# A change to a kernel

A Trainium2 kernel in Tile for eight cores. Each change is traced through the code before it is run; then its result is given, and at the end why.

## The inputs

From the reference program:

~~~python
D_MODEL = 1024
BATCH = 1
SEQ = 256
DEPTH = 1
MOBA_HEAD_DIM = 64
MOBA_HEADS = (D_MODEL // 2) // MOBA_HEAD_DIM
MOBA_WIDTH = MOBA_HEADS * MOBA_HEAD_DIM
MOBA_BLOCK = 256
MOBA_TOPK = 3
Q_BLOCK = 128
GLA_HEADS = 4
GLA_VAL_DIM = (D_MODEL // 2) // GLA_HEADS
GLA_KEY_DIM = GLA_VAL_DIM // 2
GLA_VWIDTH = GLA_HEADS * GLA_VAL_DIM
GLA_KWIDTH = GLA_HEADS * GLA_KEY_DIM
GLA_GATE_RANK = 16
GLA_GATE_TAU = 16.0
GLA_CHUNK = 64
MIX_WIDTH = MOBA_WIDTH + GLA_VWIDTH
IN_COLS = 3 * MOBA_WIDTH + 2 * GLA_KWIDTH + 2 * GLA_VWIDTH + GLA_GATE_RANK
D_FF = 256 * ((8 * D_MODEL // 3 + 255) // 256)
CONV_WIDTH = 3
ROPE_THETA = 10000.0
EPS = 1e-6
kernel_name = "hymba_moba_gla_convglu"
_drawn_inputs = setup_float32
def setup_float32(seed: int = 0) -> dict:
    key = jax.random.key(0)
    ks = jax.random.split(key, 16)
    f32 = jnp.float32
    D, L = D_MODEL, DEPTH
    nrm = lambda k, shape, fan: jax.random.normal(k, shape, f32) * (fan ** -0.5)
    return {
        "x": jax.random.normal(ks[0], (BATCH, SEQ, D), f32),
        "attn_norm_g": 1.0 + 0.02 * jax.random.normal(ks[1], (L, D), f32),
        "w_in": nrm(ks[2], (L, D, IN_COLS), D),
        "w_gate_up": nrm(ks[3], (L, GLA_GATE_RANK, GLA_KWIDTH), GLA_GATE_RANK),
        "b_gate": 0.1 * jax.random.normal(ks[4], (L, GLA_KWIDTH), f32),
        "gla_norm_g": 1.0 + 0.02 * jax.random.normal(ks[5], (L, GLA_HEADS, GLA_VAL_DIM), f32),
        "w_out": nrm(ks[6], (L, MIX_WIDTH, D), MIX_WIDTH),
        "ffn_norm_g": 1.0 + 0.02 * jax.random.normal(ks[7], (L, D), f32),
        "w_ffn_up": nrm(ks[8], (L, D, 2 * D_FF), D),
        "conv_w": nrm(ks[9], (L, CONV_WIDTH, 2 * D_FF), CONV_WIDTH),
        "conv_b": 0.02 * jax.random.normal(ks[10], (L, 2 * D_FF), f32),
        "w_ffn_down": nrm(ks[11], (L, D_FF, D), D_FF),
        "final_norm_g": 1.0 + 0.02 * jax.random.normal(ks[12], (D,), f32),
    }
def setup_float32(seed=0):
    import zlib
    import numpy as np
    out = dict(_drawn_inputs(seed))
    spreads = {}
    factors = {'attn_norm_g': 2.83,
     'b_gate': 3.184,
     'gla_norm_g': 6.462,
     'ffn_norm_g': 4.105,
     'conv_b': 4.192,
     'final_norm_g': 2.892}
    for name, (base, spread) in spreads.items():
        noise = np.random.default_rng([zlib.crc32(name.encode()), seed]).standard_normal(out[name].shape)
        drawn = base * np.exp(spread * noise) if base else spread * noise
        out[name] = __import__('jax').numpy.asarray(drawn.astype(out[name].dtype))
    for name, factor in factors.items():
        out[name] = (out[name] * factor).astype(out[name].dtype)
    return out
def setup_inputs():
    return {k: jnp.asarray(v).astype(jnp.bfloat16) for k, v in setup_float32(0).items()}
~~~

## The kernel

This version passes the check below.

~~~python
import contextlib
import numpy as np
import ml_dtypes
import concourse.bass as bass
from concourse import mybir
BF = mybir.dt.bfloat16
F32 = mybir.dt.float32
AF = mybir.ActivationFunctionType
OP = mybir.AluOpType
AX = mybir.AxisListType
RG = [list(range(8))]
S = 256
EPS = 1e-6
FT = [(0, 128), (128, 128), (256, 96)]
def input_shard_spec():
    ax = ("core_a", "core_b", "hbm")
    return {"w_out": (None, None, ax), "w_ffn_down": (None, ax, None)}
def _consts():
    bf = ml_dtypes.bfloat16
    p = np.arange(128)[:, None]
    n = np.arange(128)[None, :]
    dup = (p % 64 == n % 64).astype(np.float32)
    pos = np.arange(S, dtype=np.float64)[None, :]
    d = np.arange(128)[:, None] % 64
    inv = 1.0 / (10000.0 ** ((d % 32) / 32.0))
    ang = pos * inv
    cs = np.where(p < 64, np.cos(ang), np.where(d < 32, -np.sin(ang), np.sin(ang)))
    sel = [(4 * (p % 16) + q == np.arange(64)[None, :]).astype(np.float32) for q in range(4)]
    k = np.arange(64)
    blk = np.where(k[:, None] // 4 == k[None, :] // 4, 1.0 / 1024, 0.0).astype(np.float32)
    return (np.concatenate([dup, cs], 1).astype(bf),
            np.concatenate(sel, 1).astype(bf), blk)
def kernel(tc, ins, outs):
    nc = tc.nc
    dcs_np, sel_np, blk_np = _consts()
    dcs_d = nc.inline_tensor(dcs_np, name="c_dcs")
    sel_d = nc.inline_tensor(sel_np, name="c_sel")
    blk_d = nc.inline_tensor(blk_np, name="c_blk")
    pe, ve, ac, gp, sy = nc.tensor, nc.vector, nc.scalar, nc.gpsimd, nc.sync
    w_in = ins["w_in"][0].rearrange("(k p) c -> p k c", p=128)
    x_d = ins["x"][0]
    ET = mybir.EngineType
    with tc.sbuf_pool(name="sb", bufs=1) as P, tc.psum_pool(name="ps", bufs=1) as Q, \
            tc.manual_schedule(engines={ET.PE, ET.Activation, ET.DVE, ET.SP}), contextlib.ExitStack() as stack:
        def sb(shape, dt, name):
            return P.tile(shape, dt, name=name)
        def ps(shape, dt, name, bank):
            return Q.tile(shape, dt, name=name, tag=f"b{bank}")
        xin = [sb([128, 1024], BF, f"x{i}") for i in range(2)]
        prm = sb([8, 128], BF, "prm")
        dcs = sb([128, 384], BF, "dcs")
        wA = sb([128, 8, 16], BF, "wA")
        wB = sb([128, 8, 2, 64], BF, "wB")
        wD = sb([128, 8, 2, 128], BF, "wD")
        wC = sb([128, 8, 4, 64], BF, "wC")
        gup = sb([17, 64], BF, "gup")
        gB = sb([128, 64], BF, "gB")
        sy.dma_start(out=xin[0][:], in_=x_d[0:128, :])
        pid = sy.partition_id()
        o64 = pid * 64
        hh = pid // 2
        oth = (hh * 4 + 1 - pid) * 64
        ac.dma_start(out=prm[:], in_=ins["attn_norm_g"][0].rearrange("(k p) -> k p", p=128))
        ac.dma_start(out=xin[1][:], in_=x_d[128:256, :])
        ac.preload_act_table_set("natural_log_exp_and_others")
        sy.dma_start(out=wA[:], in_=w_in[:, :, 3072:3088])
        sy.dma_start(out=wB[:, :, 0, :], in_=w_in[:, :, bass.ds(hh * 64 + 1536, 64)])
        sy.dma_start(out=wB[:, :, 1, :], in_=w_in[:, :, bass.ds(hh * 64 + 1792, 64)])
        sy.dma_start(out=gup[0:16, :], in_=ins["w_gate_up"][0][:, bass.ds(hh * 64, 64)])
        sy.dma_start(out=gup[16:17, :], in_=ins["b_gate"][:, bass.ds(hh * 64, 64)])
        sy.dma_start(out=wD[:, :, 1, 0:64], in_=w_in[:, :, bass.ds(o64 + 512, 64)])
        sy.dma_start(out=dcs[:], in_=dcs_d[:])
        sy.dma_start(out=wD[:, :, 0, 0:64], in_=w_in[:, :, bass.ds(o64, 64)])
        sy.dma_start(out=wC[:, :, 0, :], in_=w_in[:, :, bass.ds(o64 + 2560, 64)])
        sy.dma_start(out=wC[:, :, 1, :], in_=w_in[:, :, bass.ds(o64 + 2048, 64)])
        sy.dma_start(out=wC[:, :, 2, :], in_=w_in[:, :, bass.ds(oth + 2048, 64)])
        sy.dma_start(out=wC[:, :, 3, :], in_=w_in[:, :, bass.ds(o64 + 1024, 64)])
        gcol = sb([128, 1], BF, "gcol")
        sy.dma_start(out=gB[:], in_=ins["gla_norm_g"].rearrange("o h d -> o (h d)")[0, bass.ds(o64, 64)].partition_broadcast(128))
        wO = sb([128, 8, 128], BF, "wO")
        wo_d = ins["w_out"][0].rearrange("(s r q) d -> s q r d", s=2, q=64)
        for s in range(2):
            sy.dma_start(out=wO[s * 64:(s + 1) * 64], in_=wo_d[s])
        sy.dma_start(out=gcol[:], in_=ins["ffn_norm_g"].rearrange("o d -> d o")[bass.ds(pid * 128, 128), :])
        cvr = sb([8, 352], BF, "cvr")
        sy.dma_start(out=cvr[0:6, :], in_=ins["conv_w"][0].rearrange("j (h c) -> (j h) c", h=2)[:, bass.ds(pid * 352, 352)])
        sy.dma_start(out=cvr[6:8, :], in_=ins["conv_b"].rearrange("o (h c) -> (o h) c", h=2)[:, bass.ds(pid * 352, 352)])
        wU = [sb([128, 4, 2, 352], BF, f"wU{k}") for k in range(2)]
        wu_d = ins["w_ffn_up"][0].rearrange("(k p) (h c) -> p k h c", p=128, h=2)
        def load_up(k, h):
            sy.dma_start(out=wU[k][:, :, h, :], in_=wu_d[:, k * 4:k * 4 + 4, h, bass.ds(pid * 352, 352)])
        load_up(0, 0)
        load_up(0, 1)
        load_up(1, 0)
        load_up(1, 1)
        wF = sb([128, 3, 1024], BF, "wF")
        wf_d = ins["w_ffn_down"][0]
        sel = sb([128, 256], BF, "sel")
        blk = sb([64, 64], F32, "blk")
        fg = sb([64, 256], BF, "fg")
        dup, cs = dcs[:, 0:128], dcs[:, 128:384]
        one = sb([128, 128], BF, "one")
        ve.memset(one[:], 1.0)
        wrm = sb([128, 512], BF, "wrm")
        ve.memset(wrm[:], 0.0)
        eps = sb([128, 1], F32, "eps")
        ve.memset(eps[:], EPS)
        inv1k = sb([128, 1], BF, "inv1k")
        ve.memset(inv1k[:], 1.0 / 1024)
        lr = sb([17, 256], BF, "lr")
        ve.memset(lr[:], 1.0)
        c18 = sb([128, 192], BF, "c18")
        ve.memset(c18[:], 0.125)
        ident = sb([128, 128], BF, "ident")
        U = sb([128, 128], BF, "U")
        Bm = sb([128, 128], BF, "Bm")
        Dm = sb([128, 128], BF, "Dm")
        mneg = sb([128, 128], BF, "mneg")
        kh = sb([128, 4, 256], BF, "kh")
        msk = sb([128, 2, 192], BF, "msk")
        hs = [sb([128, 2, 258], BF, f"hs{t}") for t in range(3)]
        xz = [sb([128, 8, 16, 4], BF, f"xz{a}") for a in range(2)]
        xsl = sb([128, 2, 128], BF, "xsl")
        cR = sb([128, 256], F32, "cR")
        R = sb([128, 256], F32, "R")
        gp.affine_select(ident[:], one[:], [[1, 128]], OP.is_equal, 0.0, base=0, channel_multiplier=-1)
        gp.affine_select(U[:], one[:], [[1, 128]], OP.is_ge, 0.0, base=0, channel_multiplier=-1)
        gp.affine_select(Bm[:], one[:], [[32, 4], [0, 32]], OP.is_ge, 0.0, base=15, channel_multiplier=-1)
        gp.tensor_tensor(Dm[:], U[:], Bm[:], OP.subtract)
        gp.affine_select(mneg[:], wrm[:, 0:128], [[-1, 128]], OP.is_ge, -1e30, base=0, channel_multiplier=1)
        for h in range(4):
            ve.memset(kh[:, h], 0.0)
        gp.tensor_copy(wD[:, :, 1, 64:96], wD[:, :, 1, 32:64])
        gp.tensor_copy(wD[:, :, 1, 96:128], wD[:, :, 1, 0:32])
        gp.tensor_copy(wD[:, :, 0, 64:96], wD[:, :, 0, 32:64])
        gp.tensor_copy(wD[:, :, 0, 96:128], wD[:, :, 0, 0:32])
        for r in range(2):
            gp.affine_select(msk[:, r, 0:128], c18[:, 0:128], [[64, 4], [1, 32]], OP.is_ge, 0.0, base=32 * r,
                             channel_multiplier=-1)
            gp.affine_select(msk[:, r, 128:192], c18[:, 0:64], [[64, 2], [1, 32]], OP.is_ge, 0.0, base=32 * r,
                             channel_multiplier=-1)
        def warm(n, bank):
            w = ps([128, 512], F32, f"wm{nc.next_id()}", bank)
            for _ in range(n):
                pe.matmul(w[:], lhsT=wrm[:, 0:128], rhs=wrm[:], start=True, stop=True)
        warm(5, 5)
        ss = sb([128, 2], F32, "ss")
        rs = sb([128, 2], F32, "rs")
        junk = sb([128, 1024], BF, "junk")
        xT = sb([128, 8, 256], BF, "xT")
        gat = sb([128, 8], F32, "gat")
        pg = ps([128, 8], BF, "pg", 7)
        pxT = [[ps([128, 4, 128], BF, f"pxT{i}{b}", ((0, 1), (3, 4))[i][b]) for b in range(2)] for i in range(2)]
        def tr(i, k):
            pe.transpose(pxT[i][k // 4][:, k % 4, :], xin[i][:, k * 128:(k + 1) * 128], ident[:])
        def ev(i, b):
            ve.tensor_tensor(xT[:, 4 * b:4 * b + 4, i * 128:(i + 1) * 128], pxT[i][b][:],
                             gat[:, 4 * b:4 * b + 4].unsqueeze(2).to_broadcast([128, 4, 128]), OP.mult)
        pe.transpose(pg[:], prm[0:8, :], ident[0:8, 0:8])
        ve.tensor_copy(gat[:], pg[:])
        for i in range(2):
            for k in range(8):
                tr(i, k)
            ac.activation(junk[:], xin[i][:], AF.Square, accum_out=ss[:, i:i + 1])
        ev(0, 0)
        ev(0, 1)
        ev(1, 0)
        ev(1, 1)
        lms = sb([128, 2], F32, "lms")
        nrs = sb([128, 2], F32, "nrs")
        ac.activation(lms[:], ss[:], AF.Ln, bias=eps[:], scale=1.0 / 1024)
        ac.activation(rs[:], lms[:], AF.Exp, scale=-0.5)
        rdg = sb([128, 2, 128], BF, "rdg")
        R_p = ps([128, 256], F32, "R_p", 7)
        for i in range(2):
            ac.activation(rdg[:, i, :], ident[:], AF.Copy, scale=rs[:, i:i + 1])
        lz = ps([16, 256], F32, "lz", 2)
        def lzm(i, ks):
            for k in ks:
                pe.matmul(lz[:, i * 128:(i + 1) * 128], lhsT=wA[:, k, :], rhs=xT[:, k, i * 128:(i + 1) * 128],
                          start=(k == 0), stop=(k == 7))
        lzm(0, range(8))
        lzm(1, range(4))
        for i in range(2):
            pe.matmul(R_p[:, i * 128:(i + 1) * 128], lhsT=one[:], rhs=rdg[:, i, :], start=True, stop=True)
        lzm(1, range(4, 8))
        ac.copy(R[:], R_p[:])
        ve.tensor_tensor(lr[0:16, :], lz[:], R[0:16, :], OP.mult)
        qk = [ps([128, 256], F32, f"qk{s}", (2, 4)[s]) for s in range(2)]
        def proj(s, ks):
            for k in ks:
                pe.matmul(qk[s][:], lhsT=wD[:, k, s, :], rhs=xT[:, k, :], start=(k == 0), stop=(k == 7))
        gqk = ps([128, 256], F32, "gqk", 3)
        def gproj(ks):
            for k in ks:
                pe.matmul(gqk[:], lhsT=wB[:, k].rearrange("p s c -> p (s c)"), rhs=xT[:, k, :], start=(k == 0), stop=(k == 7))
        za = sb([128, 2, 64], F32, "za")
        q2 = sb([128, 256], BF, "q2")
        k2 = sb([128, 256], BF, "k2")
        kr = sb([128, 256], BF, "kr")
        ls = sb([128, 2, 2, 64], BF, "ls")
        gqs = sb([128, 256], BF, "gqs")
        rf = sb([128, 4], F32, "rf")
        qx = sb([128, 256], BF, "qx")
        kx = sb([128, 4, 256], BF, "kx")
        qh = sb([128, 256], BF, "qh")
        mx = sb([128, 2], F32, "mx")
        sm = sb([128, 2], F32, "sm")
        pr = sb([128, 384], BF, "pr")
        vn = sb([128, 2, 192], BF, "vn")
        ex = sb([128, 2, 64], F32, "ex")
        gs = sb([128, 2, 64], F32, "gs")
        AT = sb([128, 6, 2, 32], BF, "AT")
        ATf = AT[:].rearrange("p j r t -> p (j r t)")
        osq = sb([128, 2, 128], BF, "osq")
        ors = sb([128, 2], F32, "ors")
        yn = sb([128, 2, 128], BF, "yn")
        yT = sb([128, 256], BF, "yT")
        pt = sb([128, 384], BF, "pt")
        hv = [slice(i * 128, (i + 1) * 128) for i in range(2)]
        gproj(range(5))
        zn = ps([128, 2, 64], F32, "zn", 7)
        for i in range(2):
            pe.matmul(zn[:, i, :], lhsT=lr[:, i * 128:(i + 1) * 128], rhs=gup[:], start=True, stop=True)
        gproj(range(5, 8))
        ve.tensor_tensor(cR[:], cs, R[:], OP.mult)
        ac.activation(za[:], zn[:], AF.Abs)
        ac.activation(za[:], za[:], AF.Exp, scale=-1.0)
        ac.activation(za[:], za[:], AF.Ln, bias=1.0)
        ve.tensor_tensor(gqs[:], gqk[:], R[:], OP.mult)
        ve.tensor_scalar(nrs[:], rs[:], -1.0, None, OP.mult)
        ve.tensor_scalar(lms[:], lms[:], -0.5, None, OP.mult)
        proj(1, range(5))
        gd = [ps([128, 256], F32, f"gd{s}", (0, 6)[s]) for s in range(2)]
        for s in (0, 1):
            hs_ = slice(64 * s, 64 * s + 64)
            pe.matmul(gd[s][:], lhsT=dup[hs_, :], rhs=gqs[hs_, :], start=True, stop=True)
        proj(1, range(5, 8))
        for i in range(2):
            ve.scalar_tensor_tensor(ls[:, i], zn[:, i].unsqueeze(1).to_broadcast([128, 2, 64]), 0.0,
                                    za[:, i].unsqueeze(1).to_broadcast([128, 2, 64]), OP.min, OP.subtract)
        ve.tensor_tensor(k2[:], qk[1][:], cR[:], OP.mult)
        proj(0, range(3))
        G = ps([128, 2, 256], F32, "G", 1)
        l0, l1 = [ls[:, i].rearrange("p c d -> p (c d)") for i in range(2)]
        pe.matmul(G[:, 0, 0:128], lhsT=l0, rhs=U[:], start=True, stop=True)
        pe.matmul(G[:, 0, 128:256], lhsT=l0, rhs=one[:], start=True, stop=False)
        pe.matmul(G[:, 0, 128:256], lhsT=l1, rhs=U[:], start=False, stop=True)
        pe.matmul(G[:, 1, 0:128], lhsT=l0, rhs=Dm[:], start=True, stop=True)
        pe.matmul(G[:, 1, 128:256], lhsT=l1, rhs=Dm[:], start=True, stop=True)
        proj(0, range(3, 6))
        kd = ps([128, 256], F32, "kd", 5)
        pe.matmul(kd[:], lhsT=dup, rhs=k2[:], start=True, stop=True)
        proj(0, range(6, 8))
        G4 = G[:, 0].rearrange("p (j r t) -> p j r t", j=4, r=2)
        for r in range(2):
            lo = slice(64 * r, 64 * r + 64)
            ac.activation(rf[lo, :], G4[lo, :, r, 15], AF.Copy, scale=1.0 / 16)
        ac.activation(qx[:], G[:, 1], AF.Exp, scale=1.0 / 16)
        def kexp(j):
            n = 64 * (j + 1)
            ac.activation(kx[:, j, 0:n], G[:, 0, 0:n], AF.Exp, bias=rf[:, j:j + 1], scale=-1.0 / 16)
        def khat(j):
            n = 64 * (j + 1)
            ve.tensor_tensor(kh[:, j, 0:n], gd[1][:, 0:n], kx[:, j, 0:n], OP.mult)
        sc = [ps([128, 128 * (i + 1)], F32, f"sc{i}", (4, 2)[i]) for i in range(2)]
        def smax(i):
            ve.tensor_reduce(mx[:, i:i + 1], sc[i][:], AX.X, OP.max)
            ve.tensor_scalar(mx[:, i:i + 1], mx[:, i:i + 1], -0.125, None, OP.mult)
        def sexp(i):
            ac.activation(pr[:, 128 * i:128 * (2 * i + 1)], sc[i][:], AF.Exp, bias=mx[:, i:i + 1], scale=0.125,
                          accum_out=sm[:, i:i + 1])
        vr_p = [ps([128, 256], F32, f"vr_p{i}", (7, 0)[i]) for i in range(2)]
        def vproj(i, ks=range(8)):
            for k in ks:
                pe.matmul(vr_p[i][:], lhsT=xT[:, k, i * 128:(i + 1) * 128],
                          rhs=wC[:, k].rearrange("p s c -> p (s c)"), start=(k == 0), stop=(k == 7))
        pA = [ps([128, 192], F32, f"pA{r}", (3, 5)[r]) for r in range(2)]
        def gscore(jc):
            for j, c in jc:
                for r in range(2):
                    lo = slice(64 * r, 64 * r + 64)
                    b = 2 * j + r
                    pe.matmul(pA[r][:, c * 32:(c + 1) * 32], lhsT=kh[lo, j, 128 * (c // 4):128 * (c // 4) + 128],
                              rhs=qh[lo, b * 32:(b + 1) * 32], start=True, stop=True)
        def amask(c0, c1):
            for r in range(2):
                ve.tensor_tensor(AT[:, c0:c1, r, :], pA[r][:, c0 * 32:c1 * 32].rearrange("p (j t) -> p j t", t=32),
                                 msk[:, r, c0 * 32:c1 * 32].rearrange("p (j t) -> p j t", t=32), OP.mult)
        def gateexp(i):
            ac.activation(ex[:, i], vr_p[i][:, 0:64], AF.Exp, scale=nrs[:, i:i + 1])
        def gates(i):
            ve.tensor_tensor(gs[:, i], vr_p[i][:, 0:64], gB[:], OP.mult)
        def vals(i):
            ac.activation(vn[:, i], vr_p[i][:, 64:256], AF.Copy, scale=rs[:, i:i + 1])
        def sig(i):
            ac.activation(ex[:, i], ex[:, i], AF.Ln, bias=1.0)
            ac.activation(ex[:, i], ex[:, i], AF.Exp, scale=-1.0)
            gp.tensor_tensor(gs[:, i], gs[:, i], ex[:, i], OP.mult)
        oy = [ps([128, 192], F32, f"oy{i}", (1, 2)[i]) for i in range(2)]
        def onorm(i):
            ac.activation(osq[:, i], oy[i][:, 0:128], AF.Square, accum_out=ors[:, i:i + 1])
            ac.activation(ors[:, i:i + 1], ors[:, i:i + 1], AF.Ln, bias=eps[:], scale=1.0 / 128)
            ac.activation(ors[:, i:i + 1], ors[:, i:i + 1], AF.Exp, bias=lms[:, i:i + 1], scale=-0.5)
        def ynat(i):
            ve.scalar_tensor_tensor(yn[:, i, 64:128], oy[i][:, 0:64], ors[:, i:i + 1], gs[:, i], OP.mult, OP.mult)
        def ymoba(i):
            ve.tensor_scalar(yn[:, i, 0:64], oy[i][:, 128:192], sm[:, i:i + 1], None, OP.mult)
        kexp(0)
        kexp(1)
        ac.copy(kr[:], kd[:])
        ve.tensor_tensor(qh[:], gd[0][:], qx[:], OP.mult)
        khat(0)
        khat(1)
        ve.tensor_tensor(q2[:], qk[0][:], cR[:], OP.mult)
        kexp(2)
        kexp(3)
        vproj(0)
        vals(0)
        gates(0)
        gscore(((0, 0), (1, 1)))
        pe.matmul(sc[0][:], lhsT=ident[:], rhs=mneg[:], start=True, stop=False)
        pe.matmul(sc[0][:], lhsT=q2[:, 0:128], rhs=kr[:, 0:128], start=False, stop=True)
        pe.matmul(sc[1][:, 128:256], lhsT=ident[:], rhs=mneg[:], start=True, stop=False)
        pe.matmul(sc[1][:, 128:256], lhsT=q2[:, 128:256], rhs=kr[:, 128:256], start=False, stop=True)
        pe.matmul(sc[1][:, 0:128], lhsT=q2[:, 128:256], rhs=kr[:, 0:128], start=True, stop=True)
        amask(0, 2)
        khat(2)
        smax(0)
        gateexp(0)
        vproj(1, range(4))
        sexp(0)
        pe.matmul(oy[0][:, 0:128], lhsT=ATf[:, 0:128], rhs=vn[:, 0, 0:128], start=True, stop=True)
        vproj(1, range(4, 8))
        khat(3)
        vals(1)
        gates(1)
        smax(1)
        sig(0)
        gscore(((2, 2), (2, 4), (3, 3), (3, 5)))
        pt_p = ps([128, 384], BF, "pt_p", 4)
        pe.transpose(pt_p[:, 0:128], pr[:, 0:128], ident[:])
        onorm(0)
        ve.tensor_copy(pt[:, 0:128], pt_p[:, 0:128])
        sexp(1)
        amask(2, 6)
        pe.matmul(oy[0][:, 128:192], lhsT=pt[:, 0:128], rhs=vn[:, 0, 128:192], start=True, stop=True)
        gateexp(1)
        ve.reciprocal(sm[:], sm[:])
        ymoba(0)
        ynat(0)
        yTp = ps([128, 256], BF, "yTp", 6)
        pe.transpose(yTp[:, hv[0]], yn[:, 0], ident[:])
        for b in (1, 2):
            pe.transpose(pt_p[:, b * 128:(b + 1) * 128], pr[:, b * 128:(b + 1) * 128], ident[:])
        pe.matmul(oy[1][:, 0:128], lhsT=ATf[:, 128:256], rhs=vn[:, 0, 0:128], start=True, stop=False)
        pe.matmul(oy[1][:, 0:128], lhsT=ATf[:, 256:384], rhs=vn[:, 1, 0:128], start=False, stop=True)
        ve.tensor_copy(yT[:, hv[0]], yTp[:, hv[0]])
        ve.tensor_copy(pt[:, 128:384], pt_p[:, 128:384])
        onorm(1)
        sig(1)
        warm(2, 7)
        pe.matmul(oy[1][:, 128:192], lhsT=pt[:, 128:256], rhs=vn[:, 0, 128:192], start=True, stop=False)
        pe.matmul(oy[1][:, 128:192], lhsT=pt[:, 256:384], rhs=vn[:, 1, 128:192], start=False, stop=True)
        ymoba(1)
        ynat(1)
        pe.transpose(yTp[:, hv[1]], yn[:, 1], ident[:])
        ve.tensor_copy(yT[:, hv[1]], yTp[:, hv[1]])
        gpid = gp.partition_id()
        for i in range(2):
            gp.tensor_copy(xsl[:, i, :], xin[i][:, bass.ds(gpid * 128, 128)])
        for t in range(3):
            gp.memset(hs[t][:, :, 0:2], 0.0)
        for a in range(2):
            gp.memset(xz[a][:], 0.0)
        gcf = sb([128, 1], F32, "gcf")
        Y = sb([128, 8, 256], BF, "Y")
        X1 = sb([128, 8, 256], BF, "X1")
        SS = sb([128, 8, 2], F32, "SS")
        xr = sb([128, 8, 32], BF, "xr")
        drs = [sb([128, 1024], BF, f"drecv{a}") for a in range(2)]
        FGs = [sb([64, 8, 256], BF, f"FG{a}") for a in range(2)]
        cc = stack.enter_context(tc.collective(
            replica_groups=RG, shared_outs=[t[:] for t in (Y, X1, SS, xr, *drs, *FGs)], sems=10))
        def send(i, out, in_, **kw):
            n = cc.remote_dma_broadcast_einops(out, in_, remote_sem=cc.sems[i], **kw)
            cc.wait_inc(cc.sems[i], n, acquire=[out])
        for i in range(2):
            send((0, 9)[i], Y[:, :, hv[i]], yT[:, hv[i]], repeat="R p f -> S p R f")
        ve.tensor_copy(gcf[:], gcol[:])
        cvT = sb([128, 3, 8], F32, "cvT")
        cvp = ps([128, 3, 8], BF, "cvp", 7)
        for t, (c0, cn) in enumerate(FT):
            pe.transpose(cvp[0:cn, t, :], cvr[:, c0:c0 + cn], ident[0:8, 0:8])
        ve.tensor_copy(cvT[:, 0:2, :], cvp[:, 0:2, :])
        ve.tensor_copy(cvT[0:96, 2, :], cvp[0:96, 2, :])
        def cv(t, j, h):
            cn = FT[t][1]
            return cvT[0:cn, t, j * 2 + h:j * 2 + h + 1]
        dg = [None] + [sb([FT[t][1], 2, 3, FT[t][1]], BF, f"dg{t}") for t in (1, 2)]
        for h in range(2):
            for j in range(3):
                ve.tensor_scalar(dg[1][:, h, j, :], ident[:], cv(1, j, h), None, OP.mult)
                ac.activation(dg[2][:, h, j, :], ident[0:96, 0:96], AF.Copy, scale=cv(2, j, h))
        x1p = [ps([128, 128], F32, f"x1p{i}", (5, 3)[i]) for i in range(2)]
        x1g = sb([128, 256], BF, "x1g")
        sqs = sb([128, 256], BF, "sqs")
        x1o = sb([128, 256], BF, "x1o")
        ssp = ps([128, 2], F32, "ssp", 4)
        sso = sb([128, 2], F32, "sso")
        for i in range(2):
            pe.matmul(x1p[i][:], lhsT=xsl[:, i, :], rhs=ident[:], start=True, stop=False)
        warm(2, 0)
        for i in range(2):
            for r in range(8):
                pe.matmul(x1p[i][:], lhsT=wO[:, r, :], rhs=Y[:, r, hv[i]], start=False, stop=(r == 7))
            if i == 0:
                warm(2, 0)
        for i in range(2):
            ve.tensor_scalar(x1g[:, hv[i]], x1p[i][:], gcf[:], None, OP.mult)
            ac.activation(sqs[:, hv[i]], x1p[i][:], AF.Square)
        for i in range(2):
            ac.copy(x1o[:, hv[i]], x1p[i][:])
        for i in range(2):
            pe.matmul(ssp[:, i:i + 1], lhsT=sqs[:, hv[i]], rhs=inv1k[:], start=True, stop=True)
        warm(3, 0)
        ve.tensor_copy(sso[:], ssp[:])
        for i in range(2):
            send(1 + i, X1[:, :, hv[i]], x1g[:, hv[i]], repeat="R p f -> S p R f")
        send(3, SS[:], sso[:], repeat="R p f -> S p R f")
        send(4, xr[:], x1o[:], rearrange="R d (S t) -> S d R t", sizes=dict(t=32))
        tot = sb([128, 2], F32, "tot")
        ve.memset(wF[0:1, :, 0:1], 0.0)
        for t, (c0, cn) in enumerate(FT):
            sy.dma_start(out=wF[0:cn, t, :], in_=wf_d[c0:c0 + cn, :])
        sy.dma_start(out=sel[:], in_=sel_d[:])
        sy.dma_start(out=blk[:], in_=blk_d[:])
        sy.dma_start(out=fg[:], in_=ins["final_norm_g"].rearrange("(q j) -> q j", q=4).partition_broadcast(16))
        hT = [sb([128, 256], BF, f"hT{t}") for t in range(3)]
        hps = [ps([128, 2, 256], F32, f"hp{t}", t) for t in range(3)]
        def up(t, lo, n, hs_=(0, 1), ks=range(8)):
            c0, cn = FT[t]
            for h in hs_:
                for k in ks:
                    pe.matmul(hps[t][0:cn, h, lo:lo + n], lhsT=wU[k // 4][:, k % 4, h, c0:c0 + cn], rhs=X1[:, k, lo:lo + n],
                              start=(k == 0), stop=(k == 7))
        up(0, 0, 128)
        up(1, 0, 128)
        up(0, 128, 128)
        ve.tensor_reduce(tot[:], SS[:].rearrange("p r i -> p i r"), AX.X, OP.add)
        ac.activation(tot[:], tot[:], AF.Ln, bias=eps[:])
        ac.activation(tot[:], tot[:], AF.Exp, scale=-0.5)
        rd2 = sb([128, 2, 128], BF, "rd2")
        rbp = ps([128, 256], F32, "rbp", 7)
        for i in range(2):
            ve.tensor_scalar(rd2[:, i, :], ident[:], tot[:, i:i + 1], None, OP.mult)
            pe.matmul(rbp[:, i * 128:(i + 1) * 128], lhsT=one[:], rhs=rd2[:, i, :], start=True, stop=True)
        ac.preload_act_table_set("silu_and_others")
        rb = sb([128, 256], F32, "rb")
        ve.tensor_copy(rb[:], rbp[:])
        up(1, 128, 128)
        up(2, 0, 256)
        def scale(t):
            cn = FT[t][1]
            ve.tensor_tensor(hs[t][0:cn, :, 2:258], hps[t][0:cn], rb[0:cn].unsqueeze(1).to_broadcast([cn, 2, 256]), OP.mult)
        gts = [sb([128, 256], BF, f"gt{t}") for t in range(3)]
        def silu(t, g, vbias):
            cn = FT[t][1]
            ac.activation(gts[t][0:cn, :], g, AF.Silu, bias=cv(t, 3, 0) if vbias else 0.0)
        def gate(t, v, vbias):
            cn = FT[t][1]
            v4, g4 = [y.rearrange("p (s a t) -> p s a t", a=2, t=16) for y in (v, gts[t][0:cn, :])]
            for a in range(2):
                o = hT[t][0:cn, a * 128:(a + 1) * 128].rearrange("p (s t) -> p s t", t=16)
                if vbias:
                    ve.scalar_tensor_tensor(o, v4[:, :, a, :], cv(t, 3, 1), g4[:, :, a, :], OP.add, OP.mult)
                else:
                    ve.tensor_tensor(o, v4[:, :, a, :], g4[:, :, a, :], OP.mult)
        cvb = [sb([128, 2, 256], BF, "cv0")]
        def tap2(t, h):
            cn = FT[t][1]
            ac.activation(cvb[t][0:cn, h, :], hs[t][0:cn, h, 2:258], AF.Identity, bias=cv(t, 3, h), scale=cv(t, 2, h))
        def taps(t, h, js=(1, 0)):
            cn = FT[t][1]
            c = cvb[t][0:cn, h, :]
            for j in js:
                ve.scalar_tensor_tensor(c, hs[t][0:cn, h, j:j + 256], cv(t, j, h), c, OP.mult, OP.add)
        scale(0)
        tap2(0, 0)
        tap2(0, 1)
        scale(1)
        taps(0, 0)
        silu(0, cvb[0][:, 0, :], False)
        taps(0, 1, (1,))
        scale(2)
        taps(0, 1, (0,))
        gate(0, cvb[0][:, 1, :], False)
        hc = [None] + [ps([128, 2, 256], F32, f"hc{t}", (7, 0)[t - 1]) for t in (1, 2)]
        def conv_pe(t):
            cn = FT[t][1]
            for h in range(2):
                for j in range(3):
                    pe.matmul(hc[t][0:cn, h, :], lhsT=dg[t][:, h, j, :], rhs=hs[t][0:cn, h, j:j + 256], start=(j == 0), stop=(j == 2))
        dps = [[ps([128, 512], F32, f"dp{a}{h}", ((3, 4), (5, 6))[a][h]) for h in range(2)] for a in range(2)]
        def down(t, a):
            cn = FT[t][1]
            for h in range(2):
                pe.matmul(dps[a][h][:], lhsT=hT[t][0:cn, a * 128:(a + 1) * 128], rhs=wF[0:cn, t, h * 512:(h + 1) * 512],
                          start=(t == 0), stop=(t == 2))
        conv_pe(1)
        silu(1, hc[1][:, 0, :], True)
        gate(1, hc[1][:, 1, :], True)
        conv_pe(2)
        silu(2, hc[2][0:96, 0, :], True)
        ac.preload_act_table_set("natural_log_exp_and_others")
        gate(2, hc[2][0:96, 1, :], True)
        for t in range(3):
            for a in range(2):
                down(t, a)
        fin = [ps([64, 256], F32, f"fin{a}", 1 + a) for a in range(2)]
        for a in range(2):
            for q in range(4):
                gp.tensor_copy(xz[a][:, 2 * q:2 * q + 2, :, q], xr[:, 2 * q:2 * q + 2, 16 * a:16 * a + 16])
            for r in range(8):
                pe.matmul(fin[a][:, (r % 2) * 128:(r % 2) * 128 + 128], lhsT=xz[a][:, r].rearrange("p t q -> p (t q)"),
                          rhs=ident[:], start=(r == 0), stop=False)
        od = outs[0][0].rearrange("(s a t) (q j) -> a (t q) s j", s=8, a=2, q=4)
        for a in range(2):
            ds_ = sb([128, 1024], BF, f"dsend{a}")
            ve.tensor_copy(ds_[:, 0:512], dps[a][0][:])
            ac.copy(ds_[:, 512:1024], dps[a][1][:])
            send(5 + a, drs[a][:], ds_[:], rearrange="R (S t) d -> S (R t) d", sizes=dict(t=16))
        fs = [sb([64, 1], F32, f"fs{a}") for a in range(2)]
        fr = [sb([64, 1], F32, f"fr{a}") for a in range(2)]
        ft = [ps([64, 1], F32, f"ft{a}", (7, 0)[a]) for a in range(2)]
        for a in range(2):
            for q in range(4):
                pe.matmul(fin[a][:], lhsT=sel[:, q * 64:(q + 1) * 64], rhs=drs[a][:, q * 256:(q + 1) * 256], start=False, stop=(q == 3))
            if a == 1:
                pe.matmul(ft[0][:], lhsT=blk[:], rhs=fs[0][:], start=True, stop=True)
                ac.activation(fr[0][:], ft[0][:], AF.Ln, bias=eps[0:64])
                ac.activation(fr[0][:], fr[0][:], AF.Exp, scale=-0.5)
            fj = sb([64, 256], BF, f"fj{a}")
            ac.activation(fj[:], fin[a][:], AF.Square, accum_out=fs[a][:])
        for a in range(2):
            if a == 1:
                pe.matmul(ft[a][:], lhsT=blk[:], rhs=fs[a][:], start=True, stop=True)
                ac.activation(fr[a][:], ft[a][:], AF.Ln, bias=eps[0:64])
                ac.activation(fr[a][:], fr[a][:], AF.Exp, scale=-0.5)
            fo = sb([64, 256], BF, f"fo{a}")
            ve.scalar_tensor_tensor(fo[:], fin[a][:], fr[a][:], fg[:], OP.mult, OP.mult)
            send(7 + a, FGs[a][:], fo[:], repeat="R p f -> S p R f")
            sy.dma_start(out=od[a], in_=FGs[a][:])
~~~

## The check

Each version is built for the chip and then run in the instruction-level simulator with its race detector on. The run must end, and the outputs must be finite and agree with the reference within bounds. A version can fail by a data race, a semaphore race, a deadlock, NaN or inf, wrong values, a read of memory that it has not written, or a refusal by the build. The simulator fills memory that was never written with NaN and refuses most reads of bytes that still belong to an earlier tile. Tile gives a tile its slot at its first write; tiles of one tag take their slots in the order in which the code first writes them, while other ready work may be reordered; a deadlock over slots is found when the kernel is built.

## Change 1, to the kernel above

~~~diff
--- before.py
+++ after.py
@@ -127,7 +127,7 @@
         gp.affine_select(U[:], one[:], [[1, 128]], OP.is_ge, 0.0, base=0, channel_multiplier=-1)
         gp.affine_select(Bm[:], one[:], [[32, 4], [0, 32]], OP.is_ge, 0.0, base=15, channel_multiplier=-1)
         gp.tensor_tensor(Dm[:], U[:], Bm[:], OP.subtract)
-        gp.affine_select(mneg[:], wrm[:, 0:128], [[-1, 128]], OP.is_ge, -1e30, base=0, channel_multiplier=1)
+        gp.affine_select(mneg[:], wrm[:, 0:128], [[-1, 128]], OP.is_ge, 1e30, base=0, channel_multiplier=1)
         for h in range(4):
             ve.memset(kh[:, h], 0.0)
         gp.tensor_copy(wD[:, :, 1, 64:96], wD[:, :, 1, 32:64])
@@ -170,10 +170,9 @@
         nrs = sb([128, 2], F32, "nrs")
         ac.activation(lms[:], ss[:], AF.Ln, bias=eps[:], scale=1.0 / 1024)
         ac.activation(rs[:], lms[:], AF.Exp, scale=-0.5)
-        rdg = sb([128, 2, 128], BF, "rdg")
+        rs16 = sb([128, 2], BF, "rs16")
+        ac.activation(rs16[:], lms[:], AF.Exp, scale=-0.5)
         R_p = ps([128, 256], F32, "R_p", 7)
-        for i in range(2):
-            ac.activation(rdg[:, i, :], ident[:], AF.Copy, scale=rs[:, i:i + 1])
         lz = ps([16, 256], F32, "lz", 2)
         def lzm(i, ks):
             for k in ks:
@@ -182,7 +181,7 @@
         lzm(0, range(8))
         lzm(1, range(4))
         for i in range(2):
-            pe.matmul(R_p[:, i * 128:(i + 1) * 128], lhsT=one[:], rhs=rdg[:, i, :], start=True, stop=True)
+            pe.matmul(R_p[:, i * 128:(i + 1) * 128], lhsT=rs16[:, i:i + 1].to_broadcast([128, 128]), rhs=ident[:], start=True, stop=True)
         lzm(1, range(4, 8))
         ac.copy(R[:], R_p[:])
         ve.tensor_tensor(lr[0:16, :], lz[:], R[0:16, :], OP.mult)
@@ -240,7 +239,6 @@
             ve.scalar_tensor_tensor(ls[:, i], zn[:, i].unsqueeze(1).to_broadcast([128, 2, 64]), 0.0,
                                     za[:, i].unsqueeze(1).to_broadcast([128, 2, 64]), OP.min, OP.subtract)
         ve.tensor_tensor(k2[:], qk[1][:], cR[:], OP.mult)
-        proj(0, range(3))
         G = ps([128, 2, 256], F32, "G", 1)
         l0, l1 = [ls[:, i].rearrange("p c d -> p (c d)") for i in range(2)]
         pe.matmul(G[:, 0, 0:128], lhsT=l0, rhs=U[:], start=True, stop=True)
@@ -248,10 +246,10 @@
         pe.matmul(G[:, 0, 128:256], lhsT=l1, rhs=U[:], start=False, stop=True)
         pe.matmul(G[:, 1, 0:128], lhsT=l0, rhs=Dm[:], start=True, stop=True)
         pe.matmul(G[:, 1, 128:256], lhsT=l1, rhs=Dm[:], start=True, stop=True)
-        proj(0, range(3, 6))
+        proj(0, range(4))
         kd = ps([128, 256], F32, "kd", 5)
         pe.matmul(kd[:], lhsT=dup, rhs=k2[:], start=True, stop=True)
-        proj(0, range(6, 8))
+        proj(0, range(4, 8))
         G4 = G[:, 0].rearrange("p (j r t) -> p j r t", j=4, r=2)
         for r in range(2):
             lo = slice(64 * r, 64 * r + 64)
@@ -265,10 +263,9 @@
             ve.tensor_tensor(kh[:, j, 0:n], gd[1][:, 0:n], kx[:, j, 0:n], OP.mult)
         sc = [ps([128, 128 * (i + 1)], F32, f"sc{i}", (4, 2)[i]) for i in range(2)]
         def smax(i):
-            ve.tensor_reduce(mx[:, i:i + 1], sc[i][:], AX.X, OP.max)
-            ve.tensor_scalar(mx[:, i:i + 1], mx[:, i:i + 1], -0.125, None, OP.mult)
+            ve.tensor_reduce(mx[:, i:i + 1], sc[i][:], AX.X, OP.min)
         def sexp(i):
-            ac.activation(pr[:, 128 * i:128 * (2 * i + 1)], sc[i][:], AF.Exp, bias=mx[:, i:i + 1], scale=0.125,
+            ac.activation(pr[:, 128 * i:128 * (2 * i + 1)], sc[i][:], AF.Exp, bias=mx[:, i:i + 1], scale=-1.0,
                           accum_out=sm[:, i:i + 1])
         vr_p = [ps([128, 256], F32, f"vr_p{i}", (7, 0)[i]) for i in range(2)]
         def vproj(i, ks=range(8)):
@@ -293,9 +290,7 @@
             ve.tensor_tensor(gs[:, i], vr_p[i][:, 0:64], gB[:], OP.mult)
         def vals(i):
             ac.activation(vn[:, i], vr_p[i][:, 64:256], AF.Copy, scale=rs[:, i:i + 1])
-        def sig(i):
-            ac.activation(ex[:, i], ex[:, i], AF.Ln, bias=1.0)
-            ac.activation(ex[:, i], ex[:, i], AF.Exp, scale=-1.0)
+        def gmul(i):
             gp.tensor_tensor(gs[:, i], gs[:, i], ex[:, i], OP.mult)
         oy = [ps([128, 192], F32, f"oy{i}", (1, 2)[i]) for i in range(2)]
         def onorm(i):
@@ -312,58 +307,61 @@
         ve.tensor_tensor(qh[:], gd[0][:], qx[:], OP.mult)
         khat(0)
         khat(1)
-        ve.tensor_tensor(q2[:], qk[0][:], cR[:], OP.mult)
+        ve.scalar_tensor_tensor(q2[:], qk[0][:], -0.125, cR[:], OP.mult, OP.mult)
         kexp(2)
         kexp(3)
         vproj(0)
-        vals(0)
-        gates(0)
         gscore(((0, 0), (1, 1)))
         pe.matmul(sc[0][:], lhsT=ident[:], rhs=mneg[:], start=True, stop=False)
         pe.matmul(sc[0][:], lhsT=q2[:, 0:128], rhs=kr[:, 0:128], start=False, stop=True)
         pe.matmul(sc[1][:, 128:256], lhsT=ident[:], rhs=mneg[:], start=True, stop=False)
         pe.matmul(sc[1][:, 128:256], lhsT=q2[:, 128:256], rhs=kr[:, 128:256], start=False, stop=True)
         pe.matmul(sc[1][:, 0:128], lhsT=q2[:, 128:256], rhs=kr[:, 0:128], start=True, stop=True)
+        vals(0)
+        gateexp(0)
+        khat(2)
         amask(0, 2)
-        khat(2)
         smax(0)
-        gateexp(0)
-        vproj(1, range(4))
+        khat(3)
+        smax(1)
+        vproj(1, range(2))
+        pe.matmul(oy[0][:, 0:128], lhsT=ATf[:, 0:128], rhs=vn[:, 0, 0:128], start=True, stop=True)
+        vproj(1, range(2, 8))
+        gscore(((2, 2), (2, 4), (3, 3), (3, 5)))
+        pt_p = ps([128, 128], BF, "pt_p", 6)
+        pt_q = ps([128, 256], BF, "pt_q", 4)
+        pe.transpose(pt_p[:], pr[:, 0:128], ident[:])
         sexp(0)
-        pe.matmul(oy[0][:, 0:128], lhsT=ATf[:, 0:128], rhs=vn[:, 0, 0:128], start=True, stop=True)
-        vproj(1, range(4, 8))
-        khat(3)
+        sexp(1)
+        gates(0)
+        ve.tensor_copy(pt[:, 0:128], pt_p[:])
+        amask(2, 6)
         vals(1)
+        gateexp(1)
+        onorm(0)
+        pe.matmul(oy[0][:, 128:192], lhsT=pt[:, 0:128], rhs=vn[:, 0, 128:192], start=True, stop=True)
+        for b in (1, 2):
+            pe.transpose(pt_q[:, (b - 1) * 128:b * 128], pr[:, b * 128:(b + 1) * 128], ident[:])
+        pe.matmul(oy[1][:, 0:128], lhsT=ATf[:, 128:256], rhs=vn[:, 0, 0:128], start=True, stop=False)
+        pe.matmul(oy[1][:, 0:128], lhsT=ATf[:, 256:384], rhs=vn[:, 1, 0:128], start=False, stop=True)
+        ve.reciprocal(sm[:], sm[:])
         gates(1)
-        smax(1)
-        sig(0)
-        gscore(((2, 2), (2, 4), (3, 3), (3, 5)))
-        pt_p = ps([128, 384], BF, "pt_p", 4)
-        pe.transpose(pt_p[:, 0:128], pr[:, 0:128], ident[:])
-        onorm(0)
-        ve.tensor_copy(pt[:, 0:128], pt_p[:, 0:128])
-        sexp(1)
-        amask(2, 6)
-        pe.matmul(oy[0][:, 128:192], lhsT=pt[:, 0:128], rhs=vn[:, 0, 128:192], start=True, stop=True)
-        gateexp(1)
-        ve.reciprocal(sm[:], sm[:])
+        ac.activation(ex[:], ex[:], AF.Ln, bias=1.0)
+        ac.activation(ex[:], ex[:], AF.Exp, scale=-1.0)
+        gmul(0)
+        gmul(1)
         ymoba(0)
+        ve.tensor_copy(pt[:, 128:384], pt_q[:])
         ynat(0)
+        pe.matmul(oy[1][:, 128:192], lhsT=pt[:, 128:256], rhs=vn[:, 0, 128:192], start=True, stop=False)
+        pe.matmul(oy[1][:, 128:192], lhsT=pt[:, 256:384], rhs=vn[:, 1, 128:192], start=False, stop=True)
+        onorm(1)
         yTp = ps([128, 256], BF, "yTp", 6)
         pe.transpose(yTp[:, hv[0]], yn[:, 0], ident[:])
-        for b in (1, 2):
-            pe.transpose(pt_p[:, b * 128:(b + 1) * 128], pr[:, b * 128:(b + 1) * 128], ident[:])
-        pe.matmul(oy[1][:, 0:128], lhsT=ATf[:, 128:256], rhs=vn[:, 0, 0:128], start=True, stop=False)
-        pe.matmul(oy[1][:, 0:128], lhsT=ATf[:, 256:384], rhs=vn[:, 1, 0:128], start=False, stop=True)
         ve.tensor_copy(yT[:, hv[0]], yTp[:, hv[0]])
-        ve.tensor_copy(pt[:, 128:384], pt_p[:, 128:384])
-        onorm(1)
-        sig(1)
-        warm(2, 7)
-        pe.matmul(oy[1][:, 128:192], lhsT=pt[:, 128:256], rhs=vn[:, 0, 128:192], start=True, stop=False)
-        pe.matmul(oy[1][:, 128:192], lhsT=pt[:, 256:384], rhs=vn[:, 1, 128:192], start=False, stop=True)
         ymoba(1)
         ynat(1)
+        warm(2, 7)
         pe.transpose(yTp[:, hv[1]], yn[:, 1], ident[:])
         ve.tensor_copy(yT[:, hv[1]], yTp[:, hv[1]])
         gpid = gp.partition_id()
@@ -449,12 +447,11 @@
         up(0, 128, 128)
         ve.tensor_reduce(tot[:], SS[:].rearrange("p r i -> p i r"), AX.X, OP.add)
         ac.activation(tot[:], tot[:], AF.Ln, bias=eps[:])
-        ac.activation(tot[:], tot[:], AF.Exp, scale=-0.5)
-        rd2 = sb([128, 2, 128], BF, "rd2")
+        tot16 = sb([128, 2], BF, "tot16")
+        ac.activation(tot16[:], tot[:], AF.Exp, scale=-0.5)
         rbp = ps([128, 256], F32, "rbp", 7)
         for i in range(2):
-            ve.tensor_scalar(rd2[:, i, :], ident[:], tot[:, i:i + 1], None, OP.mult)
-            pe.matmul(rbp[:, i * 128:(i + 1) * 128], lhsT=one[:], rhs=rd2[:, i, :], start=True, stop=True)
+            pe.matmul(rbp[:, i * 128:(i + 1) * 128], lhsT=tot16[:, i:i + 1].to_broadcast([128, 128]), rhs=ident[:], start=True, stop=True)
         ac.preload_act_table_set("silu_and_others")
         rb = sb([128, 256], F32, "rb")
         ve.tensor_copy(rb[:], rbp[:])
~~~

### Trace

1. Hunks in order.
- `mneg` fill: `-1e30` becomes `1e30`.
- `rdg` goes; `rs16` [128,2] bf16 arrives, written by a second Exp. `R_p` (bank 7) now takes `rs16[:, i:i+1].to_broadcast([128,128])` as lhsT and `ident` as rhs.
- `proj(0, ...)` is split 4+4 around `kd` instead of 3+3+2; `qk[0]` is in bank 2.
- `smax` becomes one `OP.min` reduce; `sexp` uses `scale=-1.0`; `q2` gains a factor -0.125.
- `sig` becomes `gmul`, with one Ln and one Exp over the whole of `ex`.
- The attention tail is reordered. `pt_p` shrinks to [128,128] in bank 6; new `pt_q` [128,256] is in bank 4; `yTp` stays in bank 6; `warm(2, 7)` moves later.
- `rd2` goes; `tot16` [128,2] bf16 feeds `rbp` (bank 7).

2. Mask and softmax signs. `mneg` keeps 0 where p - n >= 0, elsewhere 1e30. With q as partition p and key as column n, masked entries are those with n > p. Scores become -s/8, plus 1e30 where masked. For row 0 only column 0 is live: the min is -s00/8. The exponent is -1·(-s/8) + mx = s/8 - max(s/8), since mx = -max(s/8). Masked: -1e30 plus a small bias, so Exp gives 0. Row 127 has no mask and works alike. The old code computed 0.125·s - 0.125·max, the same quantity. `sc[1][:, 0:128]` has no mask and uses the same negated `q2`. The algebra agrees.

3. `rs16` as a weight operand. out[m,n] = sum over k of rs16[k]·ident[k,n] = rs16[n], for every m. The old result was the sum over k of one·ident[k,n]·rs[k], rounded to bf16 in `rdg`, which is the same value. A column step of 0 lies inside the step range the Trainium skill's TensorE page gives for fast weight load (-1,023 to 1,024); both operands are bf16 in SBUF. `rs16` is written by `ac.activation(rs16[:], lms[:], AF.Exp, scale=-0.5)` ahead of the matmuls, and `lms` is only rescaled later by `ve.tensor_scalar(lms[:], ...)`. The fp32 `rs` still exists for `nrs` and `vals`. `tot16` follows the same pattern: Ln into `tot`, Exp into `tot16`, then two matmuls.

4. `proj(0, ...)`. The k values run 0..3, then 4..7: `start` at k=0, `stop` at k=7, all eight present. `qk[0]` in b2 follows `lz`, whose reader `ve.tensor_tensor(lr[0:16, :], lz[:], ...)` precedes it. `kd` lies in another bank, so its `start=True` clears no bits of bank 2.

5. `ve.scalar_tensor_tensor(q2[:], qk[0][:], -0.125, cR[:], OP.mult, OP.mult)` has one PSUM tensor (`qk[0]`) and one SBUF tensor (`cR`), which respects the limit of one PSUM tensor input. Its output is bf16 in SBUF. It is legal.

6. Does the new tail put every write of `pr` ahead of its reads? `pr = sb([128, 384], BF, "pr")` has no memset. Its only writers are the two calls of `sexp`:
 `ac.activation(pr[:, 128 * i:128 * (2 * i + 1)], ...)`, giving columns 0:128 for i=0 and 128:384 for i=1.
The new order reads:
 `pe.transpose(pt_p[:], pr[:, 0:128], ident[:])`
 `sexp(0)`
 `sexp(1)`
Before, `sexp(0)` stood well ahead of the transpose, before `oy[0]`. Now the transpose comes first in code order. Could some earlier line write `pr[:, 0:128]`? Between its declaration and the transpose the calls are `kexp`, `khat`, `vproj`, `gscore`, the `sc` matmuls, `vals(0)`, `gateexp(0)`, `amask(0, 2)`, `smax(0)`, `smax(1)` and the `oy[0]` matmul. None touches `pr`.

7. Could dependency tracking turn the pair round? Dependencies come from access history in the order the code issues. At the transpose there is no earlier write of `pr`, so no read-after-write edge exists from `sexp(0)`. When `sexp(0)` is issued it sees an earlier read of the same bytes, so the edge made is write-after-read, and `sexp(0)` must follow the transpose. PE and Activation are also both in `manual_schedule`. The transpose therefore reads 128 columns of a tile that nothing has written on any schedule. It has no slot from a first write at that point either, since a tile gets its slot at its first write.

8. What follows from those bytes? `ve.tensor_copy(pt[:, 0:128], pt_p[:])` carries them to `pt`, and `oy[0][:, 128:192]` multiplies them by `vn`. With the NaN fill, NaN would reach `yn[:, 0, 0:64]` and the outputs, but the read itself is met first. The second pair does not share this: the transposes into `pt_q` for b = 1, 2 read columns 128:256 and 256:384 after `sexp(1)`.

9. Bank order for the new tiles. b6: `gd[1]`, `pt_p`, `yTp`. The last reader of `gd[1]` is `khat(3)`, now ahead of the transpose into `pt_p`. The reader of `pt_p` is the copy into `pt`, ahead of the first write of `yTp`. b4: `qk[1]`, `sc[0]`, `pt_q`; `smax(0)` and `sexp(0)` both precede the transposes into `pt_q`. b2: `sc[1]` is last read by `sexp(1)`, ahead of the first `oy[1]` matmul. b7: `warm(2, 7)` follows `vr_p[0]`, last read by `gates(0)`. No slot cycle appears from these.

10. Accumulation in `oy`. `oy[0][:, 0:128]` is a closed single-matmul group before columns 128:192 open with `start=True`, and the clear touches bits, not data. `oy[1][:, 0:128]` closes before its columns 128:192 open. In `sc[1]`, columns 128:256 close before 0:128 starts. No partial sum is lost.

11. Gates. `gateexp(0)` and `gateexp(1)` fill both halves of `ex` before the joint Ln and Exp; `gates(0)` and `gates(1)` fill `gs` before `gmul`. `ynat(0)` reads `gs[:, 0]` after `gmul(0)`. `ve.reciprocal(sm[:], sm[:])` follows both `sexp` calls and precedes `ymoba(0)`. `onorm(1)` follows its `oy[1]` matmuls. These all close.

12. Weighing. The one fault found is the transpose of `pr[:, 0:128]` ahead of its only writer, and it holds on every schedule. The forecast is a read of never-written memory. NaN further on comes behind it, and a refusal by the builder over a tile read before its first write is the less likely form.

Verdict before the run: it reads memory that it has not written, or goes out of bounds (chance of passing: 3 in 100).

### Result

The version produced NaN or inf.

~~~text
concourse.bass_interp.WorkerFailure: Worker process crashed during simulation: 1 (exit code 1), 2 (exit code 1), 3 (exit code 1), 4 (exit code 1), 5 (exit code 1), 6 (exit code 1), 7 (exit code 1), 8 (exit code 1)
Worker 1 raised bass_rust.NonfiniteError: pt_p_400 has 16384 nan elements, 100%
(The other workers' errors are in this exception's `raised`, and on stderr.)
~~~

## Trying a fix

Steps 6 and 7 found this fault. Worker 1's `pt_p_400` is `pt_p`: its 16384 elements are 128 x 128, 100% NaN, the fill of unwritten `pr[:, 0:128]`. The repair must issue `sexp(0)` before the transpose; step 8 clears the `pt_q` pair of the same slip.

~~~diff
--- before.py
+++ after.py
@@ -331,6 +331,6 @@
         pt_p = ps([128, 128], BF, "pt_p", 6)
         pt_q = ps([128, 256], BF, "pt_q", 4)
+        sexp(0)
         pe.transpose(pt_p[:], pr[:, 0:128], ident[:])
-        sexp(0)
         sexp(1)
         gates(0)
~~~

With `sexp(0)` issued first, the transpose gains a read-after-write edge on `pr[:, 0:128]`. `sexp(0)` needs only `sc[0]` and `mx`, both produced earlier, so no wait cycle appears; tiles and bank order stay the same. The remaining risk is a later fault in the reordered tail or in the `tot16` broadcast that the NaN hid. The earlier `rs16` broadcast has the same form, which makes that risk small. Chance of passing: 90 in 100.

The patched version passed the check.

The run confirms that issuing `sexp(0)` above the transpose mends the kernel in the simulator; the patched version was not run on a chip. The patch cures the fault: its one added wait is the one the data needs, and no hunk of the change is given up. `sexp(0)` could also stand higher, after `smax(0)`. The hunks passed together, so no run proves any of them alone.

## Why change 1 failed

The deciding rule comes from the dependency tracking and the stated check: an edge is taken only from accesses already issued, so a read issued ahead of every write waits for none; here the transpose takes the NaN fill. Before the change `sexp(0)` stood above the first `oy[0]` matmul, which gave the transpose its edge.

On a chip (not run) there is harm too: nothing there supplies the probabilities, so the transpose would take whatever bytes lay in `pr`, the copy would put them into `pt[:, 0:128]`, and `oy[0][:, 128:192]` would be computed from them. The printed code settles that.

The trace in hindsight. The forecast was right about the cause, which steps 6 and 7 decided, and wrong about the form of the failure.

Step 8 is false in "the read itself is met first": the message reports NaN in `pt_p`, the output of that read, not a refused read. Step 12 repeats this in "NaN further on comes behind it", so the verdict named a read of unwritten memory where the run reported NaN.

Step 6 is also incomplete in "the calls are", since `gproj` and `proj`, among others, also run between declaration and transpose; none of them touches `pr`.

Step 7's "It has no slot" follows the slot rule stated in the check, but it did not make the builder refuse the version. The version was built and simulated, which settles the doubt in step 12 about a builder refusal. The trace named no second fault, and the patched version showed none.

To carry over. When a change reorders a block of calls around a tile that has no memset, check for each moved read that the call which first writes those columns is issued above it, because Tile derives its edge from issue order and will order the write after the read.
